# A change to a kernel

A Trainium2 kernel in raw Bass. Each change is traced through the code before it is run; then its result is given, and at the end why.

## The inputs

From the reference program:

~~~python
D_MODEL = 1024
BATCH = 1
SEQ = 256
DEPTH = 2
N_MIXERS = 2
N_GLA_LAYERS = (DEPTH + 1) // 2
N_SB_LAYERS = DEPTH // 2
D_FF = 2816
EPS = 1e-6
GLA_HEADS = 4
GLA_DK = D_MODEL // 2
GLA_DV = D_MODEL
GLA_HK = GLA_DK // GLA_HEADS
GLA_HV = GLA_DV // GLA_HEADS
GLA_GATE_RANK = 16
GLA_GATE_TAU = 16.0
GLA_CHUNK = 64
GLA_IN_COLS = GLA_DK + GLA_DK + GLA_DV + GLA_DV + GLA_GATE_RANK
SB_HEADS = 16
SB_HD = D_MODEL // SB_HEADS
SB_QBLOCK = 128
SB_IN_COLS = 3 * D_MODEL
DEPTH_2 = 1
N_META = 16
NORM_EPS = 1e-6
SSM_WIDTH = D_MODEL // 2
SSM_GROUP = 16
SSM_GROUPS = SSM_WIDTH // SSM_GROUP
SSM_STATE = 64
ML_WIDTH = D_MODEL
ML_HEADS = 4
ML_HEAD_DIM = ML_WIDTH // ML_HEADS
ML_CHUNK = 64
ML_CONV = 4
ML_QKV_BLOCK = 4
PEER_HEADS = 8
PEER_NKEYS = 128
PEER_EXPERTS = PEER_NKEYS * PEER_NKEYS
PEER_TOPK = 16
PEER_QDIM = 256
PEER_HALF = PEER_QDIM // 2
PEER_TOKEN_BLOCK = 256
IN_COLS = SSM_WIDTH + 2 * ML_WIDTH + 2 * D_MODEL
_drawn_inputs = setup_inputs
def setup_inputs(seed=0):
    out = dict(first_inputs(seed))
    for name, value in second_inputs(seed + 1).items():
        if name != "x":
            out[name + "_2"] = value
    return out
def setup_inputs(seed=0):
    import zlib
    import numpy as np
    out = dict(_drawn_inputs(seed))
    spreads = {}
    factors = {'ffn2_norm': 3.636,
     'gla_o_norm': 3.187,
     'ssm_a_re_2': 64.0,
     'ssm_a_im_2': 40.656,
     'ssm_log_dt_2': 42.64,
     'ssm_b_re_2': 51.456,
     'ssm_b_im_2': 51.44,
     'ssm_c_re_2': 53.32,
     'ssm_c_im_2': 53.64,
     'ssm_w_glu_2': 10.582,
     'ssm_b_glu_2': 178.587,
     'ml_conv_b_2': 3.092,
     'ml_norm_g_2': 4.697,
     'norm2_g_2': 5.113,
     'final_norm_g_2': 21.953,
     'ml_skip_2': 3.249}
    for name, (base, spread) in spreads.items():
        noise = np.random.default_rng([zlib.crc32(name.encode()), seed]).standard_normal(out[name].shape)
        drawn = base * np.exp(spread * noise) if base else spread * noise
        out[name] = __import__('jax').numpy.asarray(drawn.astype(out[name].dtype))
    for name, factor in factors.items():
        out[name] = (out[name] * factor).astype(out[name].dtype)
    return out
~~~

## The kernel

This version passes the check below. Parts that the changes do not touch are left out, as marked.

~~~python
from contextlib import ExitStack
import numpy as np
import concourse.bass as bass
from concourse import mybir
F32 = mybir.dt.float32
BF16 = mybir.dt.bfloat16
F32R = mybir.dt.float32r
U32 = mybir.dt.uint32
ACT = mybir.ActivationFunctionType
ALU = mybir.AluOpType
AX_X = mybir.AxisListType.X
P = 128
D = 1024
DC = D // P
SEQ = 256
META = 16
TOK = SEQ + META
# ... lines 18 to 24 left out
ML_H, ML_D = 4, 256
PE_H, PE_K, PE_N = 8, 16, 128
HK = PE_H * PE_K
PE_SLOTS = 8
# ... lines 29 to 32 left out
RAW = 6
SPLIT = 4
BODY = 12
def packet_plan():
    at, n = {}, 0
    for name, count in (
# ... lines 39 to 51 stand in the diff
    ("gains", 10 * DC), ("b_gk", 4), ("o_norm", 2), ("w_lr", DC * GLA_RANK),
    ("a_re", S5_C), ("a_im", S5_C), ("log_dt", S5_C), ("s5_d", 4), ("b_glu", 4),
    ("c_re", S5_C * 32), ("c_im", S5_C * 32), ("b_re", 4 * P), ("b_im", 4 * P),
    ("conv_w", DC * 4), ("conv_b", DC), ("wq", DC * 4), ("wk", DC * 4), ("wv", DC * 4),
# ... lines 56 to 60 left out
GAIN = {n: i for i, n in enumerate(
    ("ffn1_0", "mix_0", "ffn2_0", "ffn1_1", "mix_1", "ffn2_1", "final", "norm1", "norm2", "last"))}
class Counted:
    def __init__(self, sem):
        self.sem, self.n = sem, 0
    def __call__(self, ins):
        self.n += 1
        return ins.then_inc(self.sem, 1)
    def settle(self, eng):
        eng.wait_ge(self.sem, self.n)
class Arena:
    def __init__(self, tensor, width):
        self.t, self.at, self.width = tensor, 0, width
# ... lines 74 to 85 left out
def spread(ap, n):
    return ap.unsqueeze(2).to_broadcast([ap.shape[0], ap.shape[1], n])
def bcast(ap, n):
    return ap.unsqueeze(1).to_broadcast([ap.shape[0], n, ap.shape[1]])
def raw_slot(k, n):
    return k.raw[:, n % RAW, :]
def parts_of(k, n):
    return k.split[:, n % SPLIT, 0, :], k.split[:, n % SPLIT, 1, :]
def wait_packet(k, pe, n):
    pe.wait_ge(k.lo_done, n + 1)
# ... lines 96 to 99 left out
def mm_packet(k, pe, n, out, t0=0, T=SEQ, kc=DC, col=0, width=128):
    hi, lo = (p.rearrange("p (c m) -> p c m", c=kc) for p in parts_of(k, n))
    for c in range(kc):
        last = matmul3(pe, out, hi[:, c, col:col + 128], lo[:, c, col:col + 128],
                       k.xs[:, 0, c, t0:t0 + T], k.xs[:, 1, c, t0:t0 + T], c == 0, c == kc - 1)
    return last
# ... lines 106 to 112 stand in the diff
    else:
        act.wait_ge(k.tile_done, i * BODY + (n + 1))
        act.wait_ge(k.landed[m % RAW], i * (16 * BODY // RAW) + 16 * (m // RAW + 1))
    act.activation(parts_of(k, m)[0], raw_slot(k, m), ACT.Copy).then_inc(k.hi_done, 1)
def split(k, dve, c, src, t0=0, T=SEQ):
    k.dve(dve.tensor_copy(k.xs[:, 0, c, t0:t0 + T], src))
    k.dve.settle(dve)
    return dve.tensor_tensor(k.xs[:, 1, c, t0:t0 + T], src, k.xs[:, 0, c, t0:t0 + T].bitcast(F32), ALU.subtract)
def stage_end(k, eng, who):
    k.stage[who] += 1
    eng.drain().then_inc(k.stage_sem[who], 1)
    for other, sem in k.stage_sem.items():
        if other != who:
            eng.wait_ge(sem, k.stage[who])
def norm_act(k, act, r, x, gain, T=SEQ, t0=0):
    for c in range(DC if gain is not None else 0):
        g = k.small["gains"][:, gain * DC + c:gain * DC + c + 1]
# ... lines 130 to 135 stand in the diff
    for c in range(DC):
        if c % 4 == 0:
            pe.wait_ge(k.sq_ready, 2 * r + c // 4 + 1)
        last = pe.matmul(k.ps[:, 7, 0:T], k.ones, k.sq[:, c, 0:T], start=(c == 0), stop=(c == DC - 1))
    last.then_inc(k.ss_ready, 1)
def norm_low(k, dve, q, x, gain, T=SEQ, t0=0):
    for c in range(DC):
        g = k.small["gains"][:, gain * DC + c:gain * DC + c + 1]
        dve.wait_ge(k.xh_ready, DC * q + c + 1)
        dve.scalar_tensor_tensor(out=k.xs[:, 1, c, t0:t0 + T], in0=x[:, c, :], scalar=g,
                                 in1=k.xs[:, 0, c, t0:t0 + T].bitcast(F32), op0=ALU.mult, op1=ALU.subtract
                                 ).then_inc(k.xl_ready, 1)
def norm_rstd(k, dve, r, T=SEQ):
    dve.wait_ge(k.rms_ready, r + 1)
    k.dve(dve.reciprocal(k.rstd[:, 0:T], k.rms[:, 0:T]))
    k.dve.settle(dve)
def columns_pe(k, pe, q):
    for t in range(2):
        for c in range(DC):
            last = pe.matmul(k.ps[:, 5 + t, 0:1], k.sq[:, c, t * P:(t + 1) * P], k.ones[:, 0:1],
                             start=(c == 0), stop=(c == DC - 1))
    last.then_inc(k.col_ss, 1)
# ... lines 158 to 167 stand in the diff
        k.dve_tiles += engs.count("D")
        k.act_tiles += engs.count("A")
# ... lines 170 to 172 left out
    def wait_emptied(self, pe, n):
        if self.engs[n] == "D":
            pe.wait_ge(self.k.dve_emptied, self.base[0] + self.engs[:n + 1].count("D"))
        else:
            pe.wait_ge(self.k.act_emptied, self.base[1] + self.engs[:n + 1].count("A"))
def setup(k, block):
    @block.scalar
    def _(act):
        for dst, src in k.small_loads:
            act.dma_start(dst, src).then_inc(k.small_in, 16)
        act.wait_ge(k.small_in, 16 * len(k.small_loads))
        for n in range(SPLIT):
            act.wait_ge(k.landed[n], 16)
            act.activation(parts_of(k, n)[0], raw_slot(k, n), ACT.Copy).then_inc(k.hi_done, 1)
    @block.vector
    def _(dve):
        k.dve(dve.memset(k.eps, EPS))
        k.dve(dve.memset(k.ones, 1.0))
        k.dve(dve.memset(k.one_col, 1.0))
        k.dve(dve.memset(k.neg_ones, -1.0))
        k.dve(dve.memset(k.zero_bf, 0.0))
        k.dve(dve.memset(k.ones_row, 1.0))
# ... lines 195 to 202 left out
        k.pool(pool.iota(k.iota16, pattern=[[0, 16], [1, 16]], base=0, channel_multiplier=0,
                         allow_small_or_imprecise_dtypes=True))
# ... lines 205 to 221 left out
    def _(pool):
        pool.engine_nop().then_inc(k.consts_made, 1)
# ... lines 224 to 226 left out
def all_end(k, block):
    block.scalar(lambda e: stage_end(k, e, "act"))
    block.vector(lambda e: stage_end(k, e, "dve"))
    block.tensor(lambda e: stage_end(k, e, "pe"))
def weights_in(k, block, wstream):
    @block.sync
    def _(sp):
        for n in range(RAW):
            sp.dma_start(k.raw[:, n, :], wstream[n]).then_inc(k.landed[n], 16)
        full = PACKETS // RAW
        with sp.Fori(1, full) as i:
            for s in range(RAW):
                sp.wait_ge(k.lo_done, (i - 1) * RAW + (s + 1))
# ... lines 240 to 244 left out
def low_parts(k, block, first, last):
    @block.gpsimd
    def _(pool):
        def one(n, i=None):
            pool.wait_ge(k.hi_done, n + 1 if i is None else i * BODY + (n + 1))
            hi, lo = parts_of(k, n)
            pool.tensor_tensor(lo, raw_slot(k, n), hi.bitcast(F32), ALU.subtract).then_inc(k.lo_done, 1)
        turns = (last - first) // BODY
# ... lines 253 to 262 left out
    def _(act):
        act.activation(k.s5_dt, sm["log_dt"], ACT.Exp).then_inc(k.s5_act, 1)
        act.wait_ge(k.s5_er, 1)
        act.activation(k.s5_r, k.s5_ere, ACT.Exp).then_inc(k.s5_act, 1)
        act.wait_ge(k.s5_th, 1)
        act.activation(k.s5_sin, k.s5_theta, ACT.Sin).then_inc(k.s5_act, 1)
        act.activation(k.s5_half, k.s5_theta, ACT.Sin, scale=0.5).then_inc(k.s5_act, 1)
# ... lines 270 to 350 left out
def feed_forward(k, block, q, gain, packet):
# ... lines 352 to 359 left out
    def _(act):
        norm_act(k, act, r, x, gain)
        def one(b, f):
# ... lines 363 to 380 left out
    def _(dve):
        norm_low(k, dve, e, x, gain)
        norm_rstd(k, dve, r)
        def one(b, f, n_gate, n_up, first=False):
# ... lines 385 to 414 left out
    def _(pe):
        for b in range(4):
            pe.matmul(y[:, b, :], k.zero_bf[:, 0:P], k.zero_bf, start=True, stop=False, skip_group_check=True)
        def half(w, b, n, wait, first=False):
            pe.wait_ge(k.lo_done, wait)
            hi, lo = (p.rearrange("p (c m) -> p c m", c=DC) for p in parts_of(k, n))
# ... lines 421 to 426 left out
        def down(b, n, wait, f, stop=False):
            pe.wait_ge(k.h_ready, f)
            pe.wait_ge(k.lo_done, wait)
            hi, lo = parts_of(k, n)
# ... lines 431 to 452 left out
def add_projection(k, block, packet, ready, count):
    tiles = Tiles(k, ["D"] * 8)
    @block.tensor
    def _(pe):
        for n in range(8):
            if n == 0:
                pe.wait_ge(ready, count)
            tiles.wait_free(pe, n)
            wait_packet(k, pe, packet + n)
            mm_packet(k, pe, packet + n, k.ps[:, n % 4, 0:SEQ]).then_inc(k.tile_done, 1)
    @block.scalar
    def _(act):
        for n in range(8):
            refill(k, act, packet + n)
    @block.vector
    def _(dve):
        for n in range(8):
            dve.wait_ge(k.tile_done, packet + n + 1)
            xb = k.x[:, n, META:TOK]
            dve.tensor_tensor(xb, k.ps[:, n % 4, 0:SEQ], xb, ALU.add).then_inc(k.dve_emptied, 1)
    all_end(k, block)
def wide_packets(k, pe, n0, banks, free):
    for j in range(4):
# ... lines 476 to 478 left out
        hi, lo = (p.rearrange("p (c m) -> p c m", c=2) for p in parts_of(k, n0 + j))
# ... lines 480 to 485 left out
def gated_linear_attention(k, block, gain):
    x = k.x[:, :, META:TOK]
    sm, ps = k.small, k.ps
    r, e0, cq = k.norms, k.early, k.columns
# ... lines 490 to 492 left out
    mark = k.arena.at
    take = k.arena.take
    H, B, C = GLA_H, GLA_B, GLA_C
# ... lines 496 to 510 left out
    rms = take(H, SEQ)
    wlr = sm["w_lr"].rearrange("p (c m) -> p c m", c=DC)
    tiles = Tiles(k, ["D"] * 20)
    p0 = AT["gla_in"]
# ... lines 515 to 522 left out
        k.act(act.activation(az, az, ACT.Exp, scale=-1.0))
        k.act.settle(act)
        act.activation(az, az, ACT.Ln, bias=k.one_col).then_inc(k.gla_act, 1)
# ... lines 526 to 568 left out
        rstd = k.rstd[:, 0:SEQ]
# ... lines 570 to 586 left out
        for half in range(2):
# ... lines 588 to 656 left out
        for half in range(2):
# ... lines 658 to 702 left out
    k.arena.at = mark
def stick_breaking(k, block, gain):
    x = k.x[:, :, META:TOK]
    ps = k.ps
    r, e0, cq = k.norms, k.early, k.columns
# ... lines 708 to 710 left out
    mark = k.arena.at
    take = k.arena.take
    qs, ks = take(DC, SEQ), take(DC, SEQ)
    vt = take(2, D)
    ab, spl, w = take(2, 3 * P), take(2, 3 * P), take(2, 3 * P)
    tiles = Tiles(k, ["D"] * 20)
    p0 = AT["sb_in"]
# ... lines 718 to 750 left out
        rstd = k.rstd[:, 0:SEQ]
# ... lines 752 to 759 left out
        for half in range(2):
# ... lines 761 to 794 left out
        for half in range(2):
# ... lines 796 to 832 left out
    k.arena.at = mark
# ... lines 834 to 840 left out
    def _(dve):
        norm_rstd(k, dve, r)
        for c in range(DC):
            g = k.small["gains"][:, gain * DC + c:gain * DC + c + 1]
            dve.scalar_tensor_tensor(out=x[:, c, :], in0=x[:, c, :], scalar=g, in1=k.rstd[:, 0:SEQ],
                                     op0=ALU.mult, op1=ALU.mult)
    all_end(k, block)
def input_projection(k, block, gain):
    ps = k.ps
    r, e0 = k.norms, k.early
    k.norms += 1
    k.early += 1
    p0 = AT["w_in"]
    tiles = Tiles(k, ["D"] * 36)
    @block.scalar
    def _(act):
        act.wait_ge(k.s5_made, 1)
        norm_act(k, act, r, k.x, gain, TOK)
        for n in range(36):
            refill(k, act, p0 + n)
            if n >= 12:
                act.wait_ge(k.dve_emptied, tiles.base[0] + n + 1)
                s = k.sig[:, n - 12, :]
                act.activation(s, s, ACT.Sigmoid)
# ... lines 865 to 879 left out
    def _(pe):
        pe.wait_ge(k.xl_ready, DC * (e0 + 1))
        for n in range(36):
            tiles.wait_free(pe, n)
            wait_packet(k, pe, p0 + n)
            t0, T = (0, TOK) if n < 12 else (META, SEQ)
            mm_packet(k, pe, p0 + n, ps[:, n % 4, 0:T], t0, T).then_inc(k.tile_done, 1)
            if n == 0:
                norm_pe(k, pe, r, TOK)
    all_end(k, block)
def state_space(k, block):
    ps, sm = k.ps, k.small
    mark = k.arena.at
    take = k.arena.take
# ... lines 894 to 1002 left out
    k.arena.at = mark
def mlstm(k, block):
    ps, sm = k.ps, k.small
    mark = k.arena.at
    take = k.arena.take
# ... lines 1008 to 1021 left out
    rms = old[:, 6 * SEQ:8 * SEQ].rearrange("p (b t) -> p b t", b=2)
# ... lines 1023 to 1064 left out
    def _(dve):
# ... lines 1066 to 1075 left out
        for m, name in enumerate(("wq", "wk", "wv")):
            for c in range(DC):
                w4 = sm[name][:, 4 * c:4 * c + 4]
                last = dve.tensor_tensor(bd[:, m, c, :].rearrange("p (n j) -> p n j", j=4), bcast(w4, 32),
# ... lines 1080 to 1106 left out
        for h in range(ML_H):
# ... lines 1108 to 1120 left out
            sc = ML_D ** -0.5
# ... lines 1122 to 1155 left out
    def _(pe):
# ... lines 1157 to 1190 left out
        def stab(h):
            if h >= 2:
                pe.wait_ge(k.ml_exp, h - 1)
            hr = k.head_row[R, h, :]
            pe.matmul(ps[:, h % 2, 0:SEQ], hr, mx[R, META:TOK], start=True, stop=True)
            pe.matmul(ps[:, h % 2, SEQ:2 * SEQ], hr, bb[R, META:TOK], start=True, stop=True).then_inc(k.ml_mb, 1)
        stab(0)
        stab(1)
        for h in range(ML_H):
# ... lines 1200 to 1210 left out
            last.then_inc(k.ml_s, 1)
            pe.wait_ge(k.ml_sT, h + 1)
            if h >= 1:
                pe.wait_ge(k.ml_hz, h)
# ... lines 1215 to 1227 left out
            pe.wait_ge(k.ml_sq, h + 1)
            if h >= 1:
                pe.wait_ge(k.ml_rms, h)
            for e in range(2):
                last = pe.matmul(ps[:, 7, 0:SEQ], k.ones, hsq[:, b, e * SEQ:(e + 1) * SEQ], start=(e == 0), stop=(e == 1))
            last.then_inc(k.ml_ss, 1)
# ... lines 1234 to 1236 left out
    k.arena.at = mark
def mix_out(k, block):
    tiles = Tiles(k, ["D"] * 8)
    packet = AT["ml_out"]
    ps = k.ps
    @block.tensor
    def _(pe):
        for n in range(8):
            tiles.wait_free(pe, n)
            wait_packet(k, pe, packet + n)
            mm_packet(k, pe, packet + n, ps[:, n % 4, 0:SEQ]).then_inc(k.tile_done, 1)
    @block.scalar
    def _(act):
        for n in range(8):
            refill(k, act, packet + n)
    @block.vector
    def _(dve):
        for n in range(8):
            dve.wait_ge(k.tile_done, packet + n + 1)
            g, s = k.sig[:, 16 + n, :], k.sig[:, 8 + n, :]
            dve.tensor_tensor(g, g, ps[:, n % 4, 0:SEQ], ALU.mult).then_inc(k.dve_emptied, 1)
        dve.wait_ge(k.dve_emptied, tiles.base[0] + 8)
        k.dve(dve.tensor_tensor(k.sig[:, 8:16, :], k.sig[:, 8:16, :], k.sig[:, 16:24, :], ALU.add))
        k.dve.settle(dve)
        for c in range(DC):
# ... lines 1262 to 1426 stand in the diff
                    for s in range(NS):
                        pool.wait_ge(k.px_free, i * (2 * NS) + (NS * (turns * ph + half) + s + 1))
                        pool.sem_inc(k.px_go, 1)
                        pool.indirect_dma_start(rows[:, s, :], None, tab,
                                                bass.IndirectOffsetOnAxis(ap=ids[:, half, s:s + 1], axis=0)
# ... lines 1432 to 1505 stand in the diff
        gla_qk gla_st gla_copied""".split())
    (k.sb_z, k.sb_sp, k.sb_ln, k.sb_log, k.sb_av, k.sb_exp, k.sb_w) = (
        sem(n) for n in """sb_z sb_sp sb_ln sb_log sb_av sb_exp sb_w""".split())
    (k.s5_act, k.s5_er, k.s5_th, k.s5_h, k.s5_coef, k.s5_made, k.s5_y, k.s5_gelu, k.s5_sig,
     k.s5_bu, k.s5_bu_used, k.s5_cu, k.s5_ys, k.s5_yg) = (
# ... lines 1511 to 1524 stand in the diff
        name_semaphores(k, lambda n: ctx.enter_context(nc.semaphore(n)))
        width = 32700
        k.arena = Arena(ctx.enter_context(nc.sbuf_tensor("arena", [P, width], F32)), width)
        k.raw = ctx.enter_context(nc.sbuf_tensor("raw", [P, RAW, D], F32))
        k.split = ctx.enter_context(nc.sbuf_tensor("split", [P, SPLIT, 2, D], F32R))
        k.xs = ctx.enter_context(nc.sbuf_tensor("xs", [P, 2, DC, TOK], F32R))
        k.h = ctx.enter_context(nc.sbuf_tensor("h", [P, 2, 2, SEQ], F32R))
        k.ps = ctx.enter_context(nc.psum_tensor("ps", [P, 8, 512], F32))
# ... lines 1533 to 1535 left out
        k.landed = [ctx.enter_context(nc.semaphore(f"landed{s}")) for s in range(RAW)]
        k.px_in = [ctx.enter_context(nc.semaphore(f"px_in{s}")) for s in range(PE_SLOTS)]
# ... lines 1538 to 1542 left out
        k.norms = k.early = k.columns = k.mixes = k.dve_tiles = k.act_tiles = 0
        take = k.arena.take
# ... lines 1545 to 1547 left out
        k.rms, k.rstd, k.rcol = take(TOK), take(TOK), take(2)
        k.ones, k.neg_ones, k.ident = take(P), take(P), take(P)
        k.keep_ge, k.keep_gt, k.neg_tri = take(P), take(P), take(P)
        k.head_row, k.block4 = take(ML_H, P)[0:ML_H], take(32)
        k.iota16 = take(16, 16)
        k.eps, k.one_col = take(1), take(1)
# ... lines 1554 to 1565 left out
        k.sq = take(DC, TOK)
        k.gate_t, k.gate_s = take(2, SEQ), take(2, SEQ)
        shared = k.arena.at
        block = ctx.enter_context(nc.Block())
# ... lines 1570 to 1576 stand in the diff
        if upto >= 3:
            feed_forward(k, block, 1, GAIN["ffn2_0"], AT["ffn1"])
        k.arena.at = shared
        k.s5_ec, k.s5_es = take(S5_C, TOK), take(S5_C, TOK)
        tables = k.arena.at
        k.s5_big = [take(S5_C, P) for _ in range(2)]
        if upto >= 4:
# ... lines 1584 to 1590 stand in the diff
        top = width - 4 * TOK - DC * (TOK + 3) - 24 * SEQ
        k.arena.at = top
# ... lines 1593 to 1598 left out
        if upto >= 7:
            k.arena.at, k.arena.width = low, top + 4 * TOK
            mlstm(k, block)
            k.arena.width = width
        if upto >= 8:
# ... lines 1604 to 1616 stand in the diff
    a = {n: np.asarray(v) for n, v in a.items()}
    def columns(w, width=P):
        kc = w.shape[0] // P
        w = w.reshape(kc, P, w.shape[1] // width, width).transpose(2, 1, 0, 3)
        return w.reshape(-1, P, kc * width)
# ... lines 1622 to 1627 left out
    def wide(w):
        w = w.reshape(4, 2, P, w.shape[1] // 512, 512).transpose(3, 0, 2, 1, 4)
        return w.reshape(-1, P, D)
    gla_in = a["gla_w_in"][0]
# ... lines 1632 to 1643 stand in the diff
    feat = lambda v: v.reshape(-1, P).T
    gains = np.concatenate([feat(v) for v in (
# ... lines 1646 to 1674 left out
    for n, (_, w) in SMALL.items():
        assert small[n].shape == (P, w), (n, small[n].shape, w)
    tokens = lambda v: v.T.reshape(DC, P, -1).transpose(1, 0, 2)
    return {
        "wstream": wstream,
# ... lines 1680 to 1686 stand in the diff
    import concourse.bacc as bacc
    from concourse.bass_utils import run_bass_kernel_spmd
    arrays = {n: np.ascontiguousarray(v) for n, v in lay_out(inputs).items()}
    nc = bacc.Bacc("TRN2", target_bir_lowering=False, num_devices=1)
    ins = {n: nc.dram_tensor(n, v.shape, mybir.dt.from_np(v.dtype), kind="ExternalInput").ap()
# ... lines 1692 to 1696 left out
~~~

## The check

Each version is built for the chip and then run in the instruction-level simulator with its race detector on. The run must end, and the outputs must be finite and agree with the reference within bounds. A version can fail by a data race, a semaphore race, a deadlock, NaN or inf, wrong values, a read of memory that it has not written, or a refusal by the build. The simulator fills memory that was never written with NaN and refuses most reads of bytes that still belong to an earlier tile.

## Change 1, to the kernel above

~~~diff
--- before.py
+++ after.py
@@ -39,13 +39,12 @@
         ("ffn0", 3 * FT), ("gla_in", 24), ("gla_out", 8), ("ffn1", 3 * FT),
         ("ffn2", 3 * FT), ("sb_in", 24), ("sb_out", 8), ("ffn3", 3 * FT),
         ("w_in", 36), ("s5_glu", 2), ("s5_out", 4), ("ml_out", 8), ("w_out", 8),
-        ("peer_q", 16), ("peer_keys", 2),
+        ("peer_q", 16),
     ):
         at[name] = n
         n += count
     return at, n
 AT, PACKETS = packet_plan()
-SPLIT_PACKETS = AT["peer_keys"]
 SMALL = {}
 _n = 0
 for _name, _width in (
@@ -106,7 +105,7 @@
 def refill(k, act, n, i=None):
     m = n + SPLIT
     if i is None:
-        if m >= SPLIT_PACKETS:
+        if m >= PACKETS:
             return
         act.wait_ge(k.tile_done, n + 1)
         act.wait_ge(k.landed[m % RAW], 16 * (m // RAW + 1))
@@ -130,6 +129,8 @@
         act.activation(k.xs[:, 0, c, t0:t0 + T], x[:, c, :], ACT.Copy, scale=g).then_inc(k.xh_ready, 1)
     for h in range(2):
         act.activation(k.sq[:, 4 * h:4 * h + 4, 0:T], x[:, 4 * h:4 * h + 4, :], ACT.Square).then_inc(k.sq_ready, 1)
+    if r is None:
+        return
     act.wait_ge(k.ss_ready, r + 1)
     act.activation(k.rms[:, 0:T], k.ps[:, 7, 0:T], ACT.Sqrt, bias=k.eps, scale=1.0 / D).then_inc(k.rms_ready, 1)
 def norm_pe(k, pe, r, T=SEQ):
@@ -158,10 +159,14 @@
 def columns_act(k, act, q):
     act.wait_ge(k.col_ss, q + 1)
     act.activation(k.rcol, k.ps[:, 5:7, 0], ACT.Sqrt, bias=k.eps, scale=1.0 / D).then_inc(k.col_rms, 1)
-def columns_dve(k, dve, q):
+def columns_dve(k, dve, q, ready=None):
     dve.wait_ge(k.col_rms, q + 1)
-    k.dve(dve.reciprocal(k.rcol, k.rcol))
-    k.dve.settle(dve)
+    if ready is None:
+        k.dve(dve.reciprocal(k.rcol, k.rcol))
+        k.dve.settle(dve)
+    else:
+        dve.reciprocal(k.rcol, k.rcol).then_inc(ready, 1)
+        dve.wait_ge(ready, 1)
 class Tiles:
     def __init__(self, k, engs):
         self.k, self.engs, self.base = k, engs, (k.dve_tiles, k.act_tiles)
@@ -1262,165 +1267,132 @@
             split(k, dve, c, k.sig[:, 8 + c, :]).then_inc(k.mix_ready, 1)
     k.mixes += DC
     add_projection(k, block, AT["w_out"], k.mix_ready, k.mixes)
-def peer_route(k, block, gain, rows):
+def peer(k, block, gain, ins, out):
     ps, sm = k.ps, k.small
     x = k.x[:, :, META:TOK]
-    r, e0, cq = k.norms, k.early, k.columns
-    k.norms += 1
+    e0, cq = k.early, k.columns
     k.early += 1
     k.columns += 1
-    mark = k.arena.at
     take = k.arena.take
-    qT = take(16, SEQ)
-    sc = take(2, 16, P)
-    wk = take(256)
-    val = take(16, PE_K)
-    idx = take(16, PE_K).bitcast(U32)
-    idf = take(16, PE_K)
-    cand = take(PE_H, 256)
-    cv = take(PE_H, PE_K)
-    ci = take(PE_H, PE_K).bitcast(U32)
-    ab = take(2, HK).bitcast(U32)
-    abf = take(2, HK)
+    NS = PE_SLOTS
+    turns = HK // NS
+    rows_at = k.arena.at
+    k.sq = take(DC, TOK)
+    qT, keys = take(16, SEQ), take(16, PE_N)
+    rows = k.arena.t[:, rows_at:rows_at + NS * D].rearrange("p (s m) -> p s m", s=NS)
+    k.arena.at = max(k.arena.at, rows_at + NS * D)
+    sc1, sc0 = take(16, P), take(16, P)
+    sc = (sc0, sc1)
+    acc = sc0.rearrange("p a b -> p (a b)").rearrange("p (t m) -> p t m", t=2)
+    xt, ht, gain_all = k.raw[:, 0:2, :], k.raw[:, 2:4, :], k.raw[:, 4:6, :]
+    wk, cand = take(4, 256), take(4, 256)
+    val, idx, idf = take(16, PE_K), take(16, PE_K).bitcast(U32), take(16, PE_K)
+    cv, ci = take(PE_H, PE_K), take(PE_H, PE_K).bitcast(U32)
+    v16, i16 = take(2, PE_K), take(2, PE_K).bitcast(U32)
+    ab, abf, sel = take(2, HK).bitcast(U32), take(2, HK), take(2, HK)
     one = take(HK, PE_K)
     gain_rows = one.rearrange("p a b -> p (a b)")[0:1, :]
-    sel = take(2, HK)
     nm = take(PE_H)
-    p0, pk = AT["peer_q"], AT["peer_keys"]
-    tiles = Tiles(k, ["D"] * 16)
+    expert = take(4 * HK + NS).bitcast(U32)
+    gate, acts = take(2, HK), take(2, HK)
+    ids = take(2, NS).bitcast(U32)
+    dots, w8 = take(2, NS), take(NS)
+    ssq, rms = take(2), take(2)
+    p0 = AT["peer_q"]
+    tiles = Tiles(k, ["A"] * 16)
+    hp = lambda a: a.rearrange("p h k -> p (h k)")
     @block.scalar
     def _(act):
-        act.dma_start(gain_rows, rows).then_inc(k.rows_in, 16)
-        norm_act(k, act, r, x, gain)
+        act.dma_start(gain_rows, ins["rows"]).then_inc(k.rows_in, 16)
+        act.dma_start(keys, ins["keys"]).then_inc(k.keys_in, 16)
+        norm_act(k, act, None, x, gain)
         columns_act(k, act, cq)
+        def scores(n):
+            act.wait_ge(k.pr_s, n + 1)
+            act.activation(sc[n % 2][:, 4 * (n // 2):4 * (n // 2) + 4, :], ps[:, 4 + n % 4, :].rearrange("p (a b) -> p a b", a=4),
+                           ACT.Copy, scale=k.rcol[:, n % 2:n % 2 + 1]).then_inc(k.pr_sc, 1)
         for n in range(16):
             refill(k, act, p0 + n)
-        for n in range(8):
-            act.wait_ge(k.pr_s, n + 1)
-            act.activation(sc[:, n % 2, 4 * (n // 2):4 * (n // 2) + 4, :], ps[:, n % 4, :].rearrange("p (a b) -> p a b", a=4),
-                           ACT.Copy).then_inc(k.pr_sc, 1)
+            act.wait_ge(k.tile_done, p0 + n + 1)
+            act.activation(qT[:, n, :], ps[:, n % 4, 0:SEQ], ACT.Copy).then_inc(k.act_emptied, 1)
+            if n == 0:
+                act.wait_ge(k.pr_rcol, 1)
+            if n >= 5 and n % 4 == 1:
+                scores((n - 5) // 2)
+                scores((n - 5) // 2 + 1)
+        scores(6)
+        scores(7)
+        act.wait_ge(k.lo_done, PACKETS)
         for n in range(4):
             act.wait_ge(k.pr_t, n + 1)
-            act.activation(k.xt[:, n // 2, (n % 2) * 512:(n % 2 + 1) * 512], ps[:, 4 + n, :], ACT.Copy
-                           ).then_inc(k.pr_tc, 1)
+            act.activation(xt[:, n // 2, (n % 2) * 512:(n % 2 + 1) * 512], ps[:, n, :], ACT.Copy).then_inc(k.pr_tc, 1)
         for i in range(2):
             act.wait_ge(k.pr_gl, i + 1)
-            act.activation(k.gain_all[:, i, :].rearrange("p (a b) -> p a b", a=2), ps[:, 2 * i:2 * i + 2, :], ACT.Copy
+            act.activation(gain_all[:, i, :].rearrange("p (a b) -> p a b", a=2), ps[:, 2 * i:2 * i + 2, :], ACT.Copy
                            ).then_inc(k.pr_ga, 1)
-        for n in range(2):
-            act.wait_ge(k.pr_g, n + 1)
-            act.activation(k.gate[:, n, :], k.gate[:, n, :], ACT.Exp).then_inc(k.pr_e, 1)
-    @block.vector
-    def _(dve):
-        norm_low(k, dve, e0, x, gain)
-        norm_rstd(k, dve, r)
-        columns_dve(k, dve, cq)
-        for n in range(16):
-            dve.wait_ge(k.tile_done, p0 + n + 1)
-            dve.tensor_tensor(qT[:, n, :], ps[:, n % 4, 0:SEQ], k.rstd[:, 0:SEQ], ALU.mult).then_inc(k.dve_emptied, 1)
-        k.dve(dve.memset(k.expert[:, 4 * HK:], 0))
-        dve.wait_ge(k.pr_sc, 8)
-        def run(i):
-            k.dve(i)
-            k.dve.settle(dve)
-        def top16(values, scratch, v, ix):
-            run(dve.max(v[:, 0:8], values))
-            run(dve.max_index(ix[:, 0:8], v[:, 0:8], values))
-            run(dve.match_replace(scratch, v[:, 0:8], values, -3e38))
-            run(dve.max(v[:, 8:16], scratch))
-            run(dve.max_index(ix[:, 8:16], v[:, 8:16], scratch))
-        for t in range(2):
-            for n in range(16):
-                top16(sc[:, t, n, :], wk[:, 0:P], val[:, n, :], idx[:, n, :])
-            run(dve.tensor_copy(idf, idx))
-            v2 = val.rearrange("p (h i) k -> p h i k", i=2)
-            for h in range(PE_H):
-                k.dve(dve.tensor_tensor(cand[:, h, :].rearrange("p (a b) -> p a b", a=16), spread(v2[:, h, 0, :], 16),
-                                        bcast(v2[:, h, 1, :], 16), ALU.add))
-            k.dve.settle(dve)
-            for h in range(PE_H):
-                top16(cand[:, h, :], wk, cv[:, h, :], ci[:, h, :])
-            cif = ci.rearrange("p h k -> p (h k)")
-            run(dve.tensor_scalar(ab[:, 0, :], cif, 4, None, ALU.logical_shift_right))
-            run(dve.tensor_scalar(ab[:, 1, :], cif, 15, None, ALU.bitwise_and))
-            run(dve.tensor_copy(abf, ab))
-            dve.wait_ge(k.pr_ga, 2)
-            f2 = idf.rearrange("p (h i) k -> p h i k", i=2)
-            for i in range(2):
-                for h in range(PE_H):
-                    o = one[:, h * 16:(h + 1) * 16, :]
-                    k.dve(dve.tensor_tensor(o, spread(abf[:, i, h * 16:(h + 1) * 16], 16), k.iota16, ALU.is_equal))
-                    k.dve.settle(dve)
-                    k.dve(dve.tensor_tensor(o, o, bcast(f2[:, h, i, :], 16), ALU.mult))
-                k.dve.settle(dve)
-                run(dve.tensor_reduce(sel[:, i, :], one, AX_X, ALU.add))
-            run(dve.scalar_tensor_tensor(out=sel[:, 0, :], in0=sel[:, 0, :], scalar=float(PE_N), in1=sel[:, 1, :],
-                                         op0=ALU.mult, op1=ALU.add))
-            for ph in (t, t + 2):
-                k.dve(dve.tensor_copy(k.expert[:, ph * HK:(ph + 1) * HK], sel[:, 0, :]))
-            g = k.gate[:, t, :].rearrange("p (h k) -> p h k", h=PE_H)
-            dve.tensor_tensor(g, cv, cv[:, :, 0:1].to_broadcast([P, PE_H, PE_K]), ALU.subtract).then_inc(k.pr_g, 1)
-            dve.wait_ge(k.pr_e, t + 1)
-            run(dve.tensor_reduce(nm, g, AX_X, ALU.add))
-            run(dve.reciprocal(nm, nm))
-            run(dve.tensor_tensor(g, g, spread(nm, PE_K), ALU.mult))
-            dve.wait_ge(k.pr_tc, 4)
-            run(dve.scalar_tensor_tensor(out=k.ht[:, t, :], in0=k.xt[:, t, :], scalar=k.rcol[:, t:t + 1],
-                                         in1=k.gain_all[:, 0, :], op0=ALU.mult, op1=ALU.mult))
+        def exponentials(t):
+            act.wait_ge(k.pr_g, t + 1)
+            act.activation(gate[:, t, :], gate[:, t, :], ACT.Exp).then_inc(k.pr_e, 1)
+        def gelu(t):
+            act.wait_ge(k.px_dots, turns * (t + 1))
+            act.activation(acts[:, t, :], acts[:, t, :], ACT.Gelu_apprx_tanh).then_inc(k.px_gelu, 1)
+        def finish(t):
+            act.wait_ge(k.px_acc, t + 1)
+            k.act(act.activation(ht[:, t, :], acc[:, t, :], ACT.Square, accum_out=ssq[:, t:t + 1]))
+            k.act.settle(act)
+            act.activation(rms[:, t:t + 1], ssq[:, t:t + 1], ACT.Sqrt, bias=k.eps, scale=1.0 / D).then_inc(k.px_rms, 1)
+            act.wait_ge(k.px_out, t + 1)
+            act.dma_start(out[t * P:(t + 1) * P, :], acc[:, t, :]).then_inc(k.stored, 16)
+        exponentials(0)
+        gelu(0)
+        exponentials(1)
+        finish(0)
+        gelu(1)
+        finish(1)
+        act.wait_ge(k.stored, 32)
     @block.tensor
     def _(pe):
+        def scores(j):
+            for t in range(2):
+                n = 2 * j + t
+                if n >= 4:
+                    pe.wait_ge(k.pr_sc, n - 3)
+                for i in range(4):
+                    hi = 4 * j + i
+                    last = pe.matmul(ps[:, 4 + n % 4, i * P:(i + 1) * P], qT[:, hi, t * P:(t + 1) * P], keys[:, hi, :],
+                                     start=True, stop=True)
+                last.then_inc(k.pr_s, 1)
         pe.wait_ge(k.xl_ready, DC * (e0 + 1))
         for n in range(16):
             tiles.wait_free(pe, n)
             wait_packet(k, pe, p0 + n)
             mm_packet(k, pe, p0 + n, ps[:, n % 4, 0:SEQ]).then_inc(k.tile_done, 1)
             if n == 0:
-                norm_pe(k, pe, r)
                 columns_pe(k, pe, cq)
+            if n >= 4 and n % 4 == 0:
+                if n == 4:
+                    pe.wait_ge(k.col_rms, cq + 1)
+                    pe.wait_ge(k.keys_in, 16)
+                tiles.wait_emptied(pe, n - 1)
+                scores(n // 4 - 1)
         tiles.wait_emptied(pe, 15)
-        for n in range(8):
-            j, t = n // 2, n % 2
-            if n >= 4:
-                pe.wait_ge(k.pr_sc, n - 3)
-            if j % 2 == 0 and t == 0:
-                m = pk + j // 2
-                pe.wait_ge(k.landed[m % RAW], 16 * (m // RAW + 1))
-            for i in range(4):
-                hi = 4 * j + i
-                last = pe.matmul(ps[:, n % 4, i * P:(i + 1) * P], qT[:, hi, t * P:(t + 1) * P],
-                                 raw_slot(k, pk + j // 2)[:, (hi % 8) * P:(hi % 8 + 1) * P], start=True, stop=True)
-            last.then_inc(k.pr_s, 1)
-        pe.wait_ge(k.rms_ready, r + 1)
-        pe.wait_ge(k.col_rms, cq + 1)
+        scores(3)
         for n in range(4):
             t, half = n // 2, n % 2
             for i in range(4):
-                last = pe.transpose(ps[:, 4 + n, i * P:(i + 1) * P], x[:, 4 * half + i, t * P:(t + 1) * P], k.ident)
+                last = pe.transpose(ps[:, n, i * P:(i + 1) * P], x[:, 4 * half + i, t * P:(t + 1) * P], k.ident)
             last.then_inc(k.pr_t, 1)
-        pe.wait_ge(k.pr_sc, 8)
         pe.wait_ge(k.rows_in, 16)
         for g in range(2):
+            pe.wait_ge(k.pr_tc, 2 * g + 2)
             for i in range(2):
-                last = pe.matmul(ps[:, 2 * g + i, :], k.ones[0:1, :],
-                                 gain_rows[:, g * D + i * 512:g * D + (i + 1) * 512], start=True, stop=True)
+                last = pe.matmul(ps[:, 2 * g + i, :], k.ones[0:1, :], gain_rows[:, g * D + i * 512:g * D + (i + 1) * 512],
+                                 start=True, stop=True)
             last.then_inc(k.pr_gl, 1)
-    all_end(k, block)
-    k.arena.at = mark
-def peer_experts(k, block, u_tab, v_tab, out):
-    mark = k.arena.at
-    take = k.arena.take
-    NS = PE_SLOTS
-    rows = take(NS, D)
-    ids = take(2, NS).bitcast(U32)
-    dots, w8 = take(2, NS), take(NS)
-    acts = take(2, HK)
-    acc = take(2, D)
-    ssq, rms = take(2), take(2)
-    turns = HK // NS
     @block.gpsimd
     def _(pool):
         for ph in range(4):
-            tab = (u_tab, v_tab)[ph // 2]
+            tab = (ins["u_tab"], ins["v_tab"])[ph % 2]
             with pool.Fori(0, turns // 2) as i:
                 for half in range(2):
                     pool.wait_ge(k.px_ids, i * 2 + (turns * ph + half + 1))
@@ -1432,74 +1404,143 @@
                                                 ).then_inc(k.px_in[s], 16)
     @block.vector
     def _(dve):
+        norm_low(k, dve, e0, x, gain)
+        columns_dve(k, dve, cq, k.pr_rcol)
+        k.dve(dve.memset(expert[:, 4 * HK:], 0))
+        def run(i):
+            k.dve(i)
+            k.dve.settle(dve)
+        def top16_steps(values, scratch, v, ix):
+            return (lambda: dve.max(v[:, 0:8], values),
+                    lambda: dve.max_index(ix[:, 0:8], v[:, 0:8], values),
+                    lambda: dve.match_replace(scratch, v[:, 0:8], values, -3e38),
+                    lambda: dve.max(v[:, 8:16], scratch),
+                    lambda: dve.max_index(ix[:, 8:16], v[:, 8:16], scratch))
+        def candidates(out, first, second):
+            return dve.tensor_tensor(out.rearrange("p (a b) -> p a b", a=16), spread(first, 16), bcast(second, 16), ALU.add)
+        def together(lists):
+            for step in zip(*lists):
+                for s in step:
+                    k.dve(s())
+                k.dve.settle(dve)
+        def choose(t):
+            run(dve.tensor_copy(idf, idx))
+            run(dve.tensor_scalar(ab[:, 0, :], hp(ci), 4, None, ALU.logical_shift_right))
+            run(dve.tensor_scalar(ab[:, 1, :], hp(ci), 15, None, ALU.bitwise_and))
+            run(dve.tensor_copy(abf, ab))
+            dve.wait_ge(k.pr_ga, 2)
+            f2 = idf.rearrange("p (h i) k -> p h i k", i=2)
+            for i in range(2):
+                run(dve.tensor_tensor(one, spread(abf[:, i, :], 16), bcast(k.iota16[:, 0, :], HK), ALU.is_equal))
+                for h in range(PE_H):
+                    o = one[:, h * 16:(h + 1) * 16, :]
+                    k.dve(dve.tensor_tensor(o, o, bcast(f2[:, h, i, :], 16), ALU.mult))
+                k.dve.settle(dve)
+                run(dve.tensor_reduce(sel[:, i, :], one, AX_X, ALU.add))
+            run(dve.scalar_tensor_tensor(out=sel[:, 0, :], in0=sel[:, 0, :], scalar=float(PE_N), in1=sel[:, 1, :],
+                                         op0=ALU.mult, op1=ALU.add))
+            for ph in (2 * t, 2 * t + 1):
+                k.dve(dve.tensor_copy(expert[:, ph * HK:(ph + 1) * HK], sel[:, 0, :]))
+            g = gate[:, t, :].rearrange("p (h k) -> p h k", h=PE_H)
+            dve.tensor_tensor(g, cv, cv[:, :, 0:1].to_broadcast([P, PE_H, PE_K]), ALU.subtract).then_inc(k.pr_g, 1)
+            k.dve(dve.scalar_tensor_tensor(out=ht[:, t, :], in0=xt[:, t, :], scalar=k.rcol[:, t:t + 1],
+                                           in1=gain_all[:, 0, :], op0=ALU.mult, op1=ALU.mult))
+            dve.wait_ge(k.pr_e, t + 1)
+            run(dve.tensor_reduce(nm, g, AX_X, ALU.add))
+            run(dve.reciprocal(nm, nm))
+            run(dve.tensor_tensor(g, g, spread(nm, PE_K), ALU.mult))
+        for j in range(4):
+            dve.wait_ge(k.pr_sc, 2 * j + 1)
+            together([top16_steps(sc0[:, n, :], wk[:, n % 4, 0:P], val[:, n, :], idx[:, n, :])
+                      for n in range(4 * j, 4 * j + 4)])
+        for j in range(2):
+            for h in range(4 * j, 4 * j + 4):
+                k.dve(candidates(cand[:, h % 4, :], val[:, 2 * h, :], val[:, 2 * h + 1, :]))
+            k.dve.settle(dve)
+            together([top16_steps(cand[:, h % 4, :], wk[:, h % 4, :], cv[:, h, :], ci[:, h, :])
+                      for h in range(4 * j, 4 * j + 4)])
+        choose(0)
+        dve.wait_ge(k.pr_sc, 8)
         for s in range(NS):
             dve.memset(dots[:, 0, s:s + 1], 0.0).then_inc(k.px_free, 1)
-        dve.tensor_copy(ids[:, 0, :], k.expert[:, 0:NS]).then_inc(k.px_ids, 1)
-        for ph in range(4):
-            t = ph % 2
-            for_v = ph >= 2
+        dve.tensor_copy(ids[:, 0, :], expert[:, 0:NS]).then_inc(k.px_ids, 1)
+        dve.memset(dots[:, 1, 0:1], 0.0).then_inc(k.px_route, 1)
+        flat = lambda a: a.rearrange("p a b -> p (a b)")
+        def sub_key(n):
+            here = cand[:, 0, 0:P]
+            return (lambda: dve.tensor_copy(here, flat(sc1)[:, bass.ds(n * PE_N, PE_N)]),
+                    *top16_steps(here, wk[:, 0, 0:P], v16[:, 0, :], i16[:, 0, :]),
+                    lambda: dve.tensor_copy(flat(val)[:, bass.ds(n * PE_K, PE_K)], v16[:, 0, :]),
+                    lambda: dve.tensor_copy(flat(idx)[:, bass.ds(n * PE_K, PE_K)], i16[:, 0, :]))
+        def head(h):
+            return (lambda: candidates(cand[:, 0, :], flat(val)[:, bass.ds(h * (2 * PE_K), PE_K)],
+                                       flat(val)[:, bass.ds(h * (2 * PE_K) + PE_K, PE_K)]),
+                    *top16_steps(cand[:, 0, :], wk[:, 0, :], v16[:, 0, :], i16[:, 0, :]),
+                    lambda: dve.tensor_copy(flat(cv)[:, bass.ds(h * PE_K, PE_K)], v16[:, 0, :]),
+                    lambda: dve.tensor_copy(flat(ci)[:, bass.ds(h * PE_K, PE_K)], i16[:, 0, :]))
+        def turn(ph, i, half, beside=None, done=0):
+            t, for_v = ph // 2, ph % 2
+            used = lambda n: i * (2 * NS) + (NS * (turns * ph + half + 1) + n)
+            steps = beside(i * 2 + half) if beside else ()
+            dve.tensor_copy(ids[:, 1 - half, :], expert[:, bass.ds(i * (2 * NS) + (ph * HK + (half + 1) * NS), NS)]
+                            ).then_inc(k.px_ids, 1)
             if for_v:
-                dve.wait_ge(k.px_gelu, t + 1)
-                k.dve(dve.tensor_tensor(acts[:, t, :], acts[:, t, :], k.gate[:, t, :], ALU.mult))
-                k.dve(dve.memset(acc[:, t, :], 0.0))
-                k.dve.settle(dve)
-            with dve.Fori(0, turns // 2) as i:
+                dve.tensor_copy(w8, acts[:, t, bass.ds(i * (2 * NS) + half * NS, NS)]).then_inc(k.px_w, 1)
+                dve.wait_ge(k.px_w, i * 2 + (t * turns + half + 1))
+            for s in range(NS):
+                dve.wait_ge(k.px_in[s], i * 32 + 16 * (ph * turns + half + 1))
+                if for_v:
+                    if s:
+                        dve.wait_ge(k.px_free, used(s))
+                    dve.scalar_tensor_tensor(out=acc[:, t, :], in0=rows[:, s, :], scalar=w8[:, s:s + 1],
+                                             in1=acc[:, t, :], op0=ALU.mult, op1=ALU.add
+                                             ).then_inc(k.px_free, 1)
+                else:
+                    dve.tensor_tensor_reduce(rows[:, s, :], rows[:, s, :], ht[:, t, :], 1.0, 0.0, ALU.mult, ALU.add,
+                                             dots[:, half, s:s + 1]).then_inc(k.px_free, 1)
+                if steps:
+                    dve.wait_ge(k.px_route, i * (2 * NS) + (done + NS * half + s + 1))
+                    steps[s]().then_inc(k.px_route, 1)
+            dve.wait_ge(k.px_free, used(NS))
+            if not for_v:
+                dve.tensor_copy(acts[:, t, bass.ds(i * (2 * NS) + half * NS, NS)], dots[:, half, :]).then_inc(k.px_dots, 1)
+        def phase(ph, first, last, **kw):
+            with dve.Fori(first, last) as i:
                 for half in range(2):
-                    used = lambda n: i * (2 * NS) + (NS * (turns * ph + half + 1) + n)
-                    dve.tensor_copy(ids[:, 1 - half, :],
-                                    k.expert[:, bass.ds(i * (2 * NS) + (ph * HK + (half + 1) * NS), NS)]
-                                    ).then_inc(k.px_ids, 1)
-                    if for_v:
-                        dve.tensor_copy(w8, acts[:, t, bass.ds(i * (2 * NS) + half * NS, NS)]).then_inc(k.px_w, 1)
-                        dve.wait_ge(k.px_w, i * 2 + ((ph - 2) * turns + half + 1))
-                    for s in range(NS):
-                        dve.wait_ge(k.px_in[s], i * 32 + 16 * (ph * turns + half + 1))
-                        if for_v:
-                            if s:
-                                dve.wait_ge(k.px_free, used(s))
-                            dve.scalar_tensor_tensor(out=acc[:, t, :], in0=rows[:, s, :], scalar=w8[:, s:s + 1],
-                                                     in1=acc[:, t, :], op0=ALU.mult, op1=ALU.add
-                                                     ).then_inc(k.px_free, 1)
-                        else:
-                            dve.tensor_tensor_reduce(rows[:, s, :], rows[:, s, :], k.ht[:, t, :], 1.0, 0.0, ALU.mult, ALU.add,
-                                                     dots[:, half, s:s + 1]).then_inc(k.px_free, 1)
-                    dve.wait_ge(k.px_free, used(NS))
-                    if not for_v:
-                        dve.tensor_copy(acts[:, t, bass.ds(i * (2 * NS) + half * NS, NS)], dots[:, half, :]).then_inc(k.px_dots, 1)
-        dve.tensor_tensor(acc, acc, k.xt, ALU.add).then_inc(k.px_acc, 1)
-        dve.wait_ge(k.px_rms, 2)
-        k.dve(dve.reciprocal(rms, rms))
-        k.dve.settle(dve)
-        for t in range(2):
+                    turn(ph, i, half, **kw)
+        def weights(t):
+            dve.wait_ge(k.px_gelu, t + 1)
+            k.dve(dve.tensor_tensor(acts[:, t, :], acts[:, t, :], gate[:, t, :], ALU.mult))
+            k.dve(dve.memset(acc[:, t, :], 0.0))
+            k.dve.settle(dve)
+        def finish(t):
+            dve.tensor_tensor(acc[:, t, :], acc[:, t, :], xt[:, t, :], ALU.add).then_inc(k.px_acc, 1)
+            dve.wait_ge(k.px_rms, t + 1)
+            run(dve.reciprocal(rms[:, t:t + 1], rms[:, t:t + 1]))
             dve.scalar_tensor_tensor(out=acc[:, t, :], in0=acc[:, t, :], scalar=rms[:, t:t + 1],
-                                     in1=k.gain_all[:, 1, :], op0=ALU.mult, op1=ALU.mult
-                                     ).then_inc(k.px_out, 1)
-    @block.scalar
-    def _(act):
-        for t in range(2):
-            act.wait_ge(k.px_dots, turns * (t + 1))
-            act.activation(acts[:, t, :], acts[:, t, :], ACT.Gelu_apprx_tanh).then_inc(k.px_gelu, 1)
-        act.wait_ge(k.px_acc, 1)
-        for t in range(2):
-            k.act(act.activation(rows[:, t, :], acc[:, t, :], ACT.Square, accum_out=ssq[:, t:t + 1]))
-        k.act.settle(act)
-        for t in range(2):
-            act.activation(rms[:, t:t + 1], ssq[:, t:t + 1], ACT.Sqrt, bias=k.eps, scale=1.0 / D).then_inc(k.px_rms, 1)
-        for t in range(2):
-            act.wait_ge(k.px_out, t + 1)
-            act.dma_start(out[t * P:(t + 1) * P, :], acc[:, t, :]).then_inc(k.stored, 16)
-        act.wait_ge(k.stored, 32)
-    k.arena.at = mark
+                                     in1=gain_all[:, 1, :], op0=ALU.mult, op1=ALU.mult).then_inc(k.px_out, 1)
+        n = turns // 2
+        phase(0, 0, n, beside=sub_key)
+        weights(0)
+        phase(1, 0, PE_H // 2, beside=head, done=NS * 16)
+        dve.wait_ge(k.px_route, NS * (16 + PE_H) + 1)
+        choose(1)
+        phase(1, PE_H // 2, n)
+        finish(0)
+        phase(2, 0, n)
+        weights(1)
+        phase(3, 0, n)
+        finish(1)
 class Shared:
     pass
 def name_semaphores(k, sem):
     (k.lo_done, k.tile_done, k.hi_done, k.xh_ready, k.sq_ready, k.ss_ready, k.rms_ready,
      k.xl_ready, k.col_ss, k.col_rms, k.dve_emptied, k.act_emptied, k.small_in, k.consts_made,
      k.gate_ready, k.silu_ready, k.h_made, k.h_high, k.h_ready, k.mix_ready, k.rows_in,
-     k.stored) = (
+     k.keys_in, k.stored) = (
         sem(n) for n in """lo_done tile_done hi_done xh_ready sq_ready ss_ready rms_ready xl_ready col_ss
         col_rms dve_emptied act_emptied small_in consts_made gate_ready silu_ready
-        h_made h_high h_ready mix_ready rows_in stored""".split())
+        h_made h_high h_ready mix_ready rows_in keys_in stored""".split())
     (k.gla_dve, k.gla_act, k.gla_s, k.gla_silu, k.gla_o, k.gla_sq, k.gla_ss, k.gla_rms,
      k.gla_wlr, k.gla_pe, k.gla_lr, k.gla_qk, k.gla_st, k.gla_copied) = (
         sem(n) for n in """gla_dve gla_act gla_s gla_silu gla_o gla_sq gla_ss gla_rms gla_wlr gla_pe gla_lr
@@ -1511,14 +1552,15 @@
         sem(n) for n in """s5_act s5_er s5_th s5_h s5_coef s5_made s5_y s5_gelu s5_sig s5_bu s5_bu_used s5_cu
         s5_ys s5_yg""".split())
     (k.ml_conv, k.ml_xc, k.ml_qkv, k.ml_gate, k.ml_act, k.ml_dve, k.ml_mb, k.ml_den, k.ml_exp,
-     k.ml_hz, k.ml_s, k.ml_ss, k.ml_sq, k.ml_rms, k.ml_bd, k.ml_vcopied, k.ml_vt, k.ml_vtc,
+     k.ml_hz, k.ml_ss, k.ml_s, k.ml_sq, k.ml_rms, k.ml_bd, k.ml_vcopied, k.ml_vt, k.ml_vtc,
      k.ml_cc, k.ml_num, k.ml_sT) = (
-        sem(n) for n in """ml_conv ml_xc ml_qkv ml_gate ml_act ml_dve ml_mb ml_den ml_exp ml_hz ml_s ml_ss
+        sem(n) for n in """ml_conv ml_xc ml_qkv ml_gate ml_act ml_dve ml_mb ml_den ml_exp ml_hz ml_ss ml_s
         ml_sq ml_rms ml_bd ml_vcopied ml_vt ml_vtc ml_cc ml_num ml_sT""".split())
-    (k.pr_s, k.pr_sc, k.pr_t, k.pr_tc, k.pr_gl, k.pr_g, k.pr_ga, k.pr_e) = (
-        sem(n) for n in """pr_s pr_sc pr_t pr_tc pr_gl pr_g pr_ga pr_e""".split())
-    (k.px_ids, k.px_free, k.px_go, k.px_gelu, k.px_w, k.px_dots, k.px_acc, k.px_rms, k.px_out) = (
-        sem(n) for n in """px_ids px_free px_go px_gelu px_w px_dots px_acc px_rms px_out""".split())
+    (k.pr_s, k.pr_sc, k.pr_rcol, k.pr_t, k.pr_tc, k.pr_gl, k.pr_g, k.pr_ga, k.pr_e) = (
+        sem(n) for n in """pr_s pr_sc pr_rcol pr_t pr_tc pr_gl pr_g pr_ga pr_e""".split())
+    (k.px_dots, k.px_gelu, k.px_acc, k.px_rms, k.px_out, k.px_ids, k.px_free, k.px_go,
+     k.px_route, k.px_w) = (
+        sem(n) for n in """px_dots px_gelu px_acc px_rms px_out px_ids px_free px_go px_route px_w""".split())
 def build_program(nc, ins, out, upto=99, probe=None):
     with ExitStack() as ctx:
         k = Shared()
@@ -1570,7 +1612,7 @@
         weights_in(k, block, ins["wstream"])
         setup(k, block)
         s5_parameters(k, block)
-        low_parts(k, block, 0, min(AT["sb_out"] + SPLIT, SPLIT_PACKETS))
+        low_parts(k, block, 0, min(AT["sb_out"] + SPLIT, PACKETS))
         feed_forward(k, block, 0, GAIN["ffn1_0"], AT["ffn0"])
         if upto >= 2:
             gated_linear_attention(k, block, GAIN["mix_0"])
@@ -1584,7 +1626,7 @@
             feed_forward(k, block, 2, GAIN["ffn1_1"], AT["ffn2"])
             stick_breaking(k, block, GAIN["mix_1"])
             s5_tables(k, block)
-            low_parts(k, block, AT["sb_out"] + SPLIT, SPLIT_PACKETS)
+            low_parts(k, block, AT["sb_out"] + SPLIT, PACKETS)
         if upto >= 5:
             feed_forward(k, block, 3, GAIN["ffn2_1"], AT["ffn3"])
             final_of_first(k, block, GAIN["final"])
@@ -1604,13 +1646,7 @@
             mix_out(k, block)
         if upto >= 9:
             k.arena.at = low
-            k.sq = take(DC, TOK)
-            k.xt, k.ht = take(2, D), take(2, D)
-            k.expert = take(4 * HK + PE_SLOTS).bitcast(U32)
-            k.gate = take(2, HK)
-            k.gain_all = take(2, D)
-            peer_route(k, block, GAIN["norm2"], ins["rows"])
-            peer_experts(k, block, ins["u_tab"], ins["v_tab"], out)
+            peer(k, block, GAIN["norm2"], ins, out)
         else:
             probe(k, block)
 def lay_out(a):
@@ -1632,12 +1668,12 @@
     sb_in = a["sb_w_in"][0]
     ffn = lambda n, i: feed(a[f"{n}_w_gate"][i], a[f"{n}_w_up"][i], a[f"{n}_w_down"][i])
     cols = 2 * GLA_H * GLA_K + 2 * D
-    keys = a["peer_sub_keys_2"][0].reshape(16, PE_N, P).transpose(2, 0, 1).reshape(P, 2, D).transpose(1, 0, 2)
+    keys = a["peer_sub_keys_2"][0].reshape(16, PE_N, P).transpose(2, 0, 1)
     parts = [
         ffn("ffn1", 0), columns(gla_in[:, :D]), wide(gla_in[:, D:2 * D]), columns(gla_in[:, 2 * D:cols]), columns(a["gla_w_out"][0]), ffn("ffn2", 0),
         ffn("ffn1", 1), columns(sb_in[:, :2 * D]), wide(sb_in[:, 2 * D:]), columns(a["sb_w_out"][0]), ffn("ffn2", 1),
         columns(a["w_in_2"][0]), columns(a["ssm_w_glu_2"][0], 256), columns(a["w_ssm_out_2"][0], 256),
-        columns(a["w_ml_out_2"][0]), columns(a["w_out_2"][0]), columns(a["peer_w_q_2"][0]), keys,
+        columns(a["w_ml_out_2"][0]), columns(a["w_out_2"][0]), columns(a["peer_w_q_2"][0]),
     ]
     wstream = np.concatenate([np.stack(p) if isinstance(p, list) else p for p in parts])
     assert wstream.shape == (PACKETS, P, D)
@@ -1680,7 +1716,7 @@
         "small": np.concatenate([small[n] for n in SMALL], 1),
         "xT": tokens(a["x"][0]), "metaT": tokens(a["meta_tokens_2"]),
         "w_gk2": a["gla_w_gk2"][0], "b_if": a["ml_b_if_2"][0].reshape(2, ML_H).T,
-        "rows": np.concatenate([a["norm2_g_2"][0], a["final_norm_g_2"]]).reshape(1, 2 * D),
+        "keys": keys, "rows": np.concatenate([a["norm2_g_2"][0], a["final_norm_g_2"]]).reshape(1, 2 * D),
         "u_tab": a["peer_u_2"][0], "v_tab": a["peer_v_2"][0],
     }
 def kernel(**inputs):
~~~

### Trace

1. Hunks in order.
- Plan: `peer_keys` (2 packets) goes and `SPLIT_PACKETS` becomes `PACKETS`.
- `refill`: new bound.
- `norm_act`: returns after the Squares when `r is None`.
- `columns_dve`: optional semaphore `ready`.
- `peer_route` and `peer_experts` merge into `peer`. `rows` now overlays `sq`, `qT`, `keys`; `xt`, `ht`, `gain_all` lie in `k.raw`; `acc` lies on `sc0`. Tiles are emptied by ACT, score banks are 4 to 7, and the norm runs without `norm_pe`.
- Pool: phases run u, v, u, v.
- Vector: `choose(1)`'s search is interleaved with the gathers through `px_route`.
- Semaphore names: `keys_in`, `pr_rcol`, `px_route` are new and some are reordered.
- `build_program`, `lay_out`: `keys` becomes a separate input [128, 16, 128].

2. Packets. FT = 2816/128 = 22, so the feed-forwards give 4·66 = 264. The projections give 64, the second layer 36+2+4+8+8 = 58, and `peer_q` 16, for a total of 402. The old `SPLIT_PACKETS` was also 402, so `low_parts` and `refill` keep their bounds. `full = 402 // 6 = 67` with remainder 0; the old 404 gave 67 and 2. The tail of `weights_in` is left out, but has nothing left to load. `wstream` loses exactly `keys`. This closes.

3. Names. Each tuple and its string match in order: `ml_hz ml_ss ml_s ml_sq` on both sides, `pr_s pr_sc pr_rcol pr_t`, and `px_dots` through `px_w`. Closed.

4. Space. Floats from `low`: `sq` 2176 + `qT` 4096 + `keys` 2048 = 8320, which covers `rows` (8192). Then come 4096 (sc), 2048 (wk, cand), 768, 256, 64, 768, 2048, 8, 520, 512, 16, 24 and 4, totalling 19452. The old routing part took 9096 + 14344 = 23440. Usage shrinks.

5. Raw overlay. ACT writes `xt` after `act.wait_ge(k.lo_done, PACKETS)`. Pool increments `lo_done` after its read of `raw`, and before that it waited for `hi_done`, which follows ACT's read and the `landed` wait. So all 402 loads and their reads precede the overlay. `gain_all` is written later on the same queue. Closed.

6. Norm, ACT side. `norm_act(k, act, None, x, gain)` issues eight Copies incrementing `xh_ready`, then two activations `act.activation(k.sq[:, 4 * h:4 * h + 4, 0:T], ..., ACT.Square).then_inc(k.sq_ready, 1)`, and returns. Who waits for these Squares before reading `k.sq`?

7. Norm, PE side. The new order is `pe.wait_ge(k.xl_ready, DC * (e0 + 1))`, `tiles.wait_free(pe, 0)`, `wait_packet(k, pe, p0)`, `mm_packet`, then `columns_pe(k, pe, cq)`. The body of `columns_pe` is printed whole: for t in 0, 1 and c in 0..7 it runs `pe.matmul(k.ps[:, 5 + t, 0:1], k.sq[:, c, t * P:(t + 1) * P], k.ones[:, 0:1], ...)`. It contains no wait. Formerly `norm_pe(k, pe, r)` stood directly before it and held `pe.wait_ge(k.sq_ready, 2 * r + c // 4 + 1)` at c = 0 and c = 4. That call has been removed, and the wait with it.

8. Could another wait order the Squares first?
- `xl_ready` comes from DVE's `norm_low`, which waits `xh_ready >= DC * q + c + 1`. Those increments belong to the Copies, which ACT issues before the Squares; nothing there follows a Square.
- `lo_done >= p0 + 1` concerns packet p0, whose high part ACT made in an earlier stage: `refill` runs SPLIT = 4 packets ahead.
- Tile 0 cannot need a tile of this list to be emptied. The body of `wait_free` is left out; ACT empties tile 0 only after `columns_act`, which waits for this `columns_pe`, so a wait on that would hang.
- The stage barrier is earlier than the Squares.
So matmul t = 0, c = 0 reads `sq[:, 0, 0:128]`, and c = 4 reads the second Square's half, with no semaphore from either write. The Trainium skill's overview page states that engines run in parallel and synchronize only through semaphores, so the 24-odd matmuls of tile 0 in between are only a delay. Two unordered accesses to the same SBUF bytes, an ACT write and a PE read, remain. On an unlucky schedule stale or partial squares enter `rcol`.

9. Column statistics and banks. `columns_pe` writes banks 5 and 6. Score n uses bank 4 + n % 4, so n = 1 and n = 2 reuse them. Before `scores(0)`, PE waits `col_rms >= cq + 1`, after ACT's read. ACT waits `pr_rcol` before using `rcol` as scale. Closed.

10. Tiles and scores. At n = 4 PE waits until tile 3 is emptied, so `qT` 0 to 3 exist, and `keys_in` 16. Scores n = 4 to 7 wait `pr_sc` 1 to 4. ACT takes scores 0, 1 at n = 5, scores 2, 3 at 9, 4, 5 at 13, and 6, 7 at the end. PE reaches tile 5 without needing `pr_sc`, so no cycle forms. Transposes use banks 0 to 3 after tile 15 is emptied, and the gain matmuls wait `pr_tc` 2 and 4. Closed.

11. Rows overlay. Pool's first gather needs `px_ids` 1 and `px_free`, which DVE raises after `dve.wait_ge(k.pr_sc, 8)`. That follows every read of `qT` and `keys` by way of `pr_s`, and PE's reads of `sq` by PE's program order, as matmuls complete in order. Closed.

12. Interleaving. `sub_key` has 1 + 5 + 2 = 8 steps and `head` also 8, equal to NS. `px_route` starts at 1. In phase 0, i = 0, half = 0, s = 0 waits 1; i = 7, half = 1, s = 7 waits 112 + 8 + 7 + 1 = 128, met by 127 steps. Phase 1 adds `done` = 128: its first wait is 129, its last 192, and the final wait is 193 = 8·24 + 1. It closes with `choose(1)` writing expert phases 2 and 3 before phase 1's tail prefetches phase 2.

13. Phase semaphores. `px_dots` reaches 16 after phase 0 and 32 after phase 2, matching `turns * (t + 1)`. `px_w` in phase 3 starts from 16 + 1. ACT's order gelu(0), exponentials(1), finish(0), gelu(1) matches DVE's order weights(0), choose(1), finish(0), weights(1). `acc` overwrites `sc0` only after DVE's own reads of it. Closed.

14. Weighing. The single fault found is the unordered read of `k.sq` in `columns_pe`: the missing `sq_ready` wait holds on every schedule. The values may well come out right, since tile 0's matmuls give ACT time, but an ordering check does not depend on that. No deadlock, space or naming fault appeared. The forecast is a data race on `k.sq`, between ACT's Square and PE's column sums.

Verdict before the run: it fails with a data race (chance of passing: 10 in 100).

### Result

The version failed with a data race.

~~~text
RaceCondition: Single-core race (core 0)
READ(arena) without proper synchronization with prior op WRITE(arena) which is Activation instruction #778, but this READ is only synchronized with Activation instructions through #777.
Prior Instruction I-9733 : ACT Activation out=[dt.float32@arena_set+7466:[[32700, 128], [272, 4], [1, 256]]] in=[dt.float32@arena_set+16:[[32700, 128], [272, 4], [1, 256]], 0, 1, 0] func=ActivationFunctionType.Square  update:S[sq_ready]++1
Current Instruction I-9884 :  PE Matmult out=[dt.float32@ps_set+2560:[[4096, 128], [1, 1]]] in=[dt.float32@arena_set+5384:[[32700, 128], [1, 1]], dt.float32@arena_set+7466:[[32700, 128], [1, 128]]] start_tensor_calc=True stop_tensor_calc=False tile_size=(128, 128) tile_position=(0, 0) 
~~~

## Trying a fix

Steps 7 and 8 found this. Prior I-9733 is ACT's first Square, which writes `arena` at 7466 and updates `sq_ready`. Current I-9884 is the first `columns_pe` matmul, reading 7466, synchronized only through Activation #777. PE needs both Squares before `columns_pe`, hence a count of 2 * k.norms + 2.

~~~diff
--- before.py
+++ after.py
@@ -1271,5 +1271,5 @@
     ps, sm = k.ps, k.small
     x = k.x[:, :, META:TOK]
-    e0, cq = k.early, k.columns
+    r, e0, cq = k.norms, k.early, k.columns
     k.early += 1
     k.columns += 1
@@ -1369,4 +1369,5 @@
             mm_packet(k, pe, p0 + n, ps[:, n % 4, 0:SEQ]).then_inc(k.tile_done, 1)
             if n == 0:
+                pe.wait_ge(k.sq_ready, 2 * r + 2)
                 columns_pe(k, pe, cq)
             if n >= 4 and n % 4 == 0:
~~~

Each earlier norm adds two to `sq_ready`, as the counts in `norm_pe` show, so 2 * r + 2 is reached only by this stage's second Square. ACT issues both Squares without waiting for PE, so the wait closes no cycle. No space is added. The count likely holds in the left-out norm stages too. The remaining risk is a second fault hidden in the overlays or the interleaved search, where recounting finds none. Chance of passing: 87 in 100.

The patched version passed the check.

The run confirms that waiting for both Squares before `columns_pe` removes the race, and that no further fault stops the check; the patched version was not run on a chip. The patch cures the fault and keeps the merged `peer` without `norm_pe`. PE gives up running the column sums before the Squares end, an overlap that was not legal without a wait. Since PE takes its instructions in order, its later tiles are held behind the same wait, as they were behind the waits in `norm_pe`. That earlier norms add two each rests partly on left-out stages, and the passing run agrees.

## Why change 1 failed

The deciding rule is in the Trainium skill's overview: engines run in parallel and synchronize only through semaphores. Before the change, `norm_pe(k, pe, r)` stood before `columns_pe(k, pe, cq)`, and its `sq_ready` waits protected the same read. A chip has the same hazard and could read stale squares into `rcol`. No version was run on a chip, so whether wrong values would appear there is not shown.

The trace in hindsight. Right outcome, right cause: the deciding steps 6 to 8 hold. The recounts hold too: 402 packets, 19452 floats against 23440, `px_route` 128, 192 and 193.

Step 2 rests on FT = 22, worked out from `D_FF` since its definition is left out. Step 8 leans on the unseen body of `wait_free` and bounds it by the hang argument.

The failing run ended at this race, so it settled nothing about steps 10 to 13. The patched version keeps the code of those steps unchanged and passed, which agrees with their finding of no deadlock and no further race.

To carry over. When a call such as `norm_pe` is deleted because its result is no longer needed, list the waits inside it and find which later accesses relied on them, whether reads or writes, on the same engine or on an engine that waits for it. Here it was `columns_pe`'s read of `k.sq`. A wait on an earlier output of the producing engine does not cover its later writes.
